# A change to a kernel

A Trainium2 kernel in raw Bass. Each change is traced through the code before it is run; then its result is given, and at the end why.

## The inputs

From the reference program:

~~~python
D_MODEL = 1024
BATCH = 1
SEQ = 512
DEPTH = 2
GDN_HEADS = 8
GDN_HEAD_DIM = 128
GDN_WIDTH = GDN_HEADS * GDN_HEAD_DIM
CONV_K = 4
GDN_CHUNK = 64
DSA_HEADS = 8
DSA_HEAD_DIM = 128
DSA_WIDTH = DSA_HEADS * DSA_HEAD_DIM
IDX_HEADS = 8
IDX_HEAD_DIM = 64
TOPK_MAX = 256
DSA_QBLK = 64
ROPE_THETA = 10000.0
FF_DIM = -(-8 * D_MODEL // (3 * 256)) * 256
NORM_EPS = 1e-6
IN_SIZES = (
    3 * GDN_WIDTH,
    GDN_WIDTH,
    GDN_HEADS,
    GDN_HEADS,
    3 * DSA_WIDTH,
    IDX_HEADS * IDX_HEAD_DIM,
    IDX_HEAD_DIM,
    IDX_HEADS,
    D_MODEL,
    D_MODEL,
)
IN_COLS = 3 * GDN_WIDTH + GDN_WIDTH + 2 * GDN_HEADS + 3 * DSA_WIDTH + IDX_HEADS * IDX_HEAD_DIM + IDX_HEAD_DIM + IDX_HEADS + 2 * D_MODEL
kernel_name = "hybrid_gdn_dsa_gated_block"
_drawn_inputs = setup_inputs
def setup_inputs(seed: int = 0) -> dict:
    key = jax.random.key(seed)
    ks = jax.random.split(key, 15)
    f32 = jnp.float32
    def normal(k, shape, scale):
        return jax.random.normal(k, shape, f32) * scale
    def gain(k, shape):
        return 1.0 + 0.02 * jax.random.normal(k, shape, f32)
    x = normal(ks[0], (BATCH, SEQ, D_MODEL), 1.0)
    norm_mix = gain(ks[1], (DEPTH, D_MODEL))
    w_in = normal(ks[2], (DEPTH, D_MODEL, IN_COLS), D_MODEL ** -0.5)
    conv_w = normal(ks[3], (DEPTH, CONV_K, 3 * GDN_WIDTH), CONV_K ** -0.5)
    a_log = jnp.log(jax.random.uniform(ks[4], (DEPTH, GDN_HEADS), f32, minval=1.0, maxval=16.0))
    dt = jnp.exp(jax.random.uniform(ks[5], (DEPTH, GDN_HEADS), f32, minval=math.log(1e-3), maxval=math.log(1e-1)))
    dt_bias = dt + jnp.log(-jnp.expm1(-dt))
    gdn_norm = gain(ks[6], (DEPTH, GDN_HEAD_DIM))
    w_out_gdn = normal(ks[7], (DEPTH, GDN_WIDTH, D_MODEL), GDN_WIDTH ** -0.5)
    w_out_dsa = normal(ks[8], (DEPTH, DSA_WIDTH, D_MODEL), DSA_WIDTH ** -0.5)
    w_o = normal(ks[9], (DEPTH, D_MODEL, D_MODEL), D_MODEL ** -0.5)
    norm_ffn = gain(ks[10], (DEPTH, D_MODEL))
    w_gate_up = normal(ks[11], (DEPTH, D_MODEL, 2 * FF_DIM), D_MODEL ** -0.5)
    w_down = normal(ks[12], (DEPTH, FF_DIM, D_MODEL), FF_DIM ** -0.5)
    norm_final = gain(ks[13], (D_MODEL,))
    return {"x": x, "norm_mix": norm_mix, "w_in": w_in, "conv_w": conv_w, "a_log": a_log,
            "dt_bias": dt_bias, "gdn_norm": gdn_norm, "w_out_gdn": w_out_gdn, "w_out_dsa": w_out_dsa,
            "w_o": w_o, "norm_ffn": norm_ffn, "w_gate_up": w_gate_up, "w_down": w_down,
            "norm_final": norm_final}
def setup_inputs(seed=0):
    import zlib
    import numpy as np
    out = dict(_drawn_inputs(seed))
    spreads = {}
    factors = {'gdn_norm': 4.998, 'norm_final': 7.504, 'norm_ffn': 3.983}
    for name, (base, spread) in spreads.items():
        noise = np.random.default_rng([zlib.crc32(name.encode()), seed]).standard_normal(out[name].shape)
        drawn = base * np.exp(spread * noise) if base else spread * noise
        out[name] = __import__('jax').numpy.asarray(drawn.astype(out[name].dtype))
    for name, factor in factors.items():
        out[name] = (out[name] * factor).astype(out[name].dtype)
    return out
~~~

## The kernel

This version passes the check below. Parts that the changes do not touch are left out, as marked.

~~~python
from contextlib import ExitStack
import numpy as np
import concourse.bass as bass
from concourse import mybir
P = 128
F32 = mybir.dt.float32
F32R = mybir.dt.float32r
ALU = mybir.AluOpType
ACT = mybir.ActivationFunctionType
DEPTH, SEQ, D = 2, 512, 1024
KD = D // P
NH, HD = 8, 128
NC = SEQ // P
# ... lines 14 to 33 left out
T_DOWN = KF
# ... lines 35 to 61 left out
Q = 32
# ... lines 63 to 71 left out
class Steps:
    def __init__(self, sem, names):
        self.sem, self.names = sem, names
        self.start = len(names) + 1
        self.at = {n: self.start + i + 1 for i, n in enumerate(names)}
        assert len(self.at) == len(names)
        self.cursor = 0
    def after(self, turn, name):
        return turn * len(self.names) + self.at[name]
    def done(self, turns):
        return turns * len(self.names) + self.start
    def step(self, name):
        assert self.names[self.cursor % len(self.names)] == name, (name, self.names[self.cursor % len(self.names)])
        self.cursor += 1
        return self.sem
def hybrid_trunk(nc, x_t, w_tiles, vecs_in, mats_in, rope_in, out_t):
    with ExitStack() as ctx:
# ... lines 89 to 91 left out
        def sb(name, shape, dt=F32, at=None):
            size = int(np.prod(shape)) * 4
            if at is None:
                at = place[0]
                place[0] += -(-size // 32) * 32
            return nc.alloc_sbuf_tensor_at(name, [P, *shape], dt, offset=at)
# ... lines 98 to 128 left out
        def slot(k):
            return X + k * ROW
# ... lines 131 to 136 left out
        un_hi = sb("un_hi", [KD, SEQ], F32R, at=slot(24))
        iq = sb("iq", [4, SEQ], at=slot(36))
        ik = sb("ik", [2, SEQ], at=slot(40))
        k_raw = sb("k_raw", [SEQ], at=slot(42))
        w_col = sb("w_col", [NC, IH], at=slot(42))
        ab_col = sb("ab_col", [NC, 16], at=slot(42) + 512)
        cos_r, sin_r, row_r = (sb(n, [SEQ], at=slot(48 + j)) for j, n in enumerate(("cos_r", "sin_r", "row_r")))
        nxt = slot(10)
# ... lines 145 to 153 left out
        z_other = sb("z_other", [NC, P], at=slot(54))
# ... lines 155 to 164 left out
        p_quad = sb("p_quad", [2 * NC, Q], at=nxt + 24 * ROW)
# ... lines 166 to 168 left out
        t_half = sb("t_half", [2 * NC, TOP], at=slot(51))
        tt_both = sb("tt_both", [2 * NC, P], at=nxt + 28 * ROW)
        tt = [tt_both[:, s * NC:(s + 1) * NC, :] for s in range(2)]
        WIDTH = 2 * NC * Q
        quads = sb("quads", [2 * WIDTH + TOP], at=slot(50))
        t_quad, tt_quad = (quads[:, j * WIDTH:(j + 1) * WIDTH].rearrange("p (i n) -> p i n", i=2 * NC) for j in range(2))
        q_d = per_head("q_d", 15)
        a_t = per_head("a_t", 16)
        qk_t = per_head("qk_t", 17)
# ... lines 178 to 191 stand in the diff
        mg_hi = sb("mg_hi", [KD, SEQ], F32R, at=sg0)
        ob_lo = sb("ob_lo", [NH, SEQ], F32R, at=ob0)
        oa_hi = sb("oa_hi", [NH, SEQ], F32R, at=rest0 + NH * ROW)
# ... lines 195 to 198 left out
        ahead_at = (slot(47), slot(50), slot(51))
        g_ahead = {m: sb(f"g_ahead{m}", [SEQ], at=at) for m, at in zip(AHEAD, ahead_at)}
        m_m = [sb(f"m_m{j}", [SEQ], at=front0 + (4 + j) * ROW) for j in range(2)]
        mid_hi = sb("mid_hi", [KF, SEQ], F32R, at=slot(0))
        mid_lo = sb("mid_lo", [KF, SEQ], F32R, at=slot(KF))
        f_tanh = [sb(f"f_tanh{j}", [SEQ], at=slot(2 * KF + j)) for j in range(2)]
        f_gate = [sb(f"f_gate{j}", [SEQ], at=slot(2 * KF + 2 + j)) for j in range(2)]
        f_mid = [sb(f"f_mid{j}", [SEQ], at=slot(2 * KF + 4 + j)) for j in range(2)]
        scale_ffn = sb("scale_ffn", [SEQ], at=slot(2 * KF + 6))
        bank = [ctx.enter_context(nc.psum_tensor(f"bank{b}", [P, SEQ], F32)) for b in range(8)]
        dense = bank[:2]
# ... lines 210 to 220 left out
        def chunks(t):
            return t[:, :].rearrange("p (c t) -> p c t", c=NC)
# ... lines 223 to 226 left out
        def quad(r):
            return slice(r * Q, (r + 1) * Q)
        def blocks_in(b, r, part):
            return b[quad(r), part * WIDTH:(part + 1) * WIDTH].rearrange("p (i n) -> p i n", i=2 * NC)
# ... lines 231 to 257 left out
        s_lo = sem_of("w_lo_done")
        s_tile = sem_of("half_tile_products_done")
        every_step = {"act": [], "dve": [], "pe": [], "pool": []}
        def steps(name, names):
            made = Steps(sem_of(name), names)
            every_step[name.rsplit("_", 1)[1]].append(made)
            return made
        ks = range(KD)
        qt4 = range(NC)
# ... lines 267 to 292 left out
        def turned(x, *which):
            return [f"{w}{x}" for w in which or ("ac", "as", "bc", "bs", "ra", "rb")]
# ... lines 295 to 306 left out
        STAGES = (["start", "kbT", "kk", "ot", "qk", "qt", "T0_"]
                  + [m for L in LOW for m in (f"P{L}_", f"Y{L}_", f"U{L}_")] + [f"P{LV[-1]}_", "vt", f"U{LV[-1]}_"]
                  + [m for c in range(NC) for m in (f"R{c}_", f"V{c}_", f"S{c}_", f"O{c}_") if m not in ("R0_", f"S{NC - 1}_")] + ["kt", "gb"])
# ... lines 310 to 316 left out
        def marks(st):
            if st in of_quads:
                return [f"{st}{r}" for r in range(P // Q)]
# ... lines 320 to 322 left out
        gdn_a = steps("gdn_act", two("kbT", "eg", "ztanh", "sqq") + ["qe"] + [f"P{L}_{r}" for L in QUADS for r in range(P // Q)]
                      + two("tmd") + [f"P{MID}_{h}_{s}" for h in range(2) for s in range(2)] + [f"ttd{r}" for r in reversed(range(P // Q))] + two(f"P{LV[-1]}_") + two("vb", *[f"{w}{c}_" for c in range(NC) for w in ("V", "osq")]) + ["osqrt"])
        gdn_v = steps("gdn_dve", two("at", "red") + ["turn"] + [m for j in range(SB - 1) for m in (f"col{j}", f"inv{j + 1}")]
                      + ["rows", "i0", "t0"] + two("qk") + [f"YU{L}_{r}" for L in QUADS for r in range(P // Q)]
                      + [f"Y{MID}_", f"U{MID}_1", f"U{MID}_0", "zact1"] + two(f"U{LV[-1]}_") + ["zact0"]
                      + [m for c in range(NC) for m in two(f"R{c}_", f"S{c}_") if m[:3] not in ("R0_", f"S{NC - 1}_")]
                      + ["ovar", "orinv"] + two("osc"))
        gdn_g = steps("gdn_pool", two("dg", f"mt{FIRST}_", "kbg", "qd", "qm"))
# ... lines 331 to 341 stand in the diff
        gate_a = steps("mergegate_act", [f"g{m}" for m in ks if m not in AHEAD])
        mrg_a = steps("merge_act", [f"hi{j}" for j in range(2)])
        mrg_v = steps("merge_dve", [m for j in range(2) for m in (f"g{j}", f"a{j}", f"b{j}", f"m{j}", f"lo{j}")])
        wo_v = steps("wo_dve", [f"h{m}" for m in ks])
# ... lines 346 to 353 left out
        def fill(early, levels, last, chunks_, tail):
# ... lines 355 to 358 left out
            weight.update(zip((f"P{LV[-1]}_", "vt", f"U{LV[-1]}_"), last))
            for c in range(NC):
                weight.update({f"{w}{c}_": n for w, n in zip("RVSO", chunks_)})
            weight.update(zip((f"V{NC - 1}_", f"O{NC - 1}_", "kt", "gb"), tail))
            return weight
        FILL_WEIGHT = {"mid": fill((12, 5, 4, 3, 3, 1, 34), (8, 9, 6, 3), (1, 2, 6), (7, 6, 5, 4), (6, 4, 6, 13)),
                       "last": fill((9, 4, 4, 3, 2, 1, 33), (8, 9, 9, 3), (1, 2, 6), (5, 5, 4, 4), (5, 12, 8, 0))}
        CONV_AT = {1: ("T0_", "T0_", "T0_", "P4_", "P4_"), 2: ("U4_", "U4_", "U4_", "P5_", "U5_"), 3: ("V0_", "V0_", "S0_", "O0_", "V1_"),
                   4: ("V1_", "V1_", "S1_", "O1_", "V2_"), 5: ("V2_", "V2_", "S2_", "O2_", "R3_"), 6: ("V3_", "V3_", "V3_")}
        SPOTS = STAGES
        def split_with(hd):
            return () if hd == NH - 1 else (hd, hd + 1) if hd == NH - 2 else (hd,)
        def dsa_tile(hd, m):
            return T0_DSA + 4 * hd + m + (len(AHEAD) if hd else 0)
        def kind_of(i):
            return "last" if i == PAIRS - 1 else "mid"
        class Plan:
            def __init__(self, kind):
                tiles = 4 + len(AHEAD) if kind == "last" else len(FR)
# ... lines 378 to 493 left out
        def _(act):
# ... lines 495 to 502 left out
            def tile_done(l, n):
                act.wait_ge(s_tile, 2 * (l * TILES + n + 1))
            def w_hi_after(l, n):
                w_hi_through(2 * (l * TILES + n) + LEAD)
            def copy(dst, src, scale=1.0):
                return nc.scalar.activation(dst, src, ACT.Copy, scale=scale)
# ... lines 509 to 514 left out
            def rms_hi(turn, *which):
                for k in which:
                    act.wait_ge(rms_v.sem, rms_v.after(turn, f"y{k}"))
                    copy(xn_hi[:, k, :], scaled_in(k)).then_inc(rms_a.step(f"hi{k}"), 1)
            def unscaled_hi(l, k):
                copy(un_hi[:, k, :], h[:, k, :], scale=vec(l, V_MIX + k)).then_inc(un_a.step(f"hi{k}"), 1)
            def swap(dst, src, block, rows):
                for b in range(0, rows, 2 * block):
                    nc.scalar.activation(dst[b:b + block, :], src[b + block:b + 2 * block, :], ACT.Copy)
                    last = nc.scalar.activation(dst[b + block:b + 2 * block, :], src[b:b + block, :], ACT.Copy)
                return last
            def index(l):
                tile_done(l, 0)
                w_hi_through(2 * l * TILES + RING - 1)
                copy(k_raw[:], bank[KEYS][:]).then_inc(idx_a.step("raw"), 1)
                act.wait_ge(rms_v.sem, rms_v.after(l, f"sum{KD - 3}"))
                def four_times(j, *groups):
                    for g in groups:
                        copy(bank[4 + j][g * IHH:(g + 1) * IHH, :], bank[KEYS][j * IHH:(j + 1) * IHH, :]).then_inc(idx_a.step(f"k{j}_{g}"), 1)
# ... lines 534 to 541 left out
                copy(row_r[:], bank[SPREAD][:]).then_inc(rms_a.step("row"), 1)
# ... lines 543 to 582 left out
            def front(l, i, m, during, split_next=True):
# ... lines 584 to 589 left out
                if n == "z":
# ... lines 591 to 594 left out
                    elif not during:
                        act.wait_ge(gdn_v.sem, gdn_v.done(l * PAIRS))
                    copy(z_of(i, s)[:], chunks(dense[j])).then_inc(front_a.step(f"raw{m}"), 1)
                else:
# ... lines 599 to 604 left out
                    copy(conv_acc[b][:], dense[j][:], scale=tap).then_inc(front_a.step(f"tap{m}"), 1)
# ... lines 606 to 610 left out
            def head_squares(l, i):
                t = l * PAIRS + i
                for s in range(2):
                    act.wait_ge(head_p.sem, head_p.after(t, f"kt{s}"))
                    for c in range(NC):
                        last = nc.scalar.activation(k_sq[s][:, c, :], chunks(bx[s])[:, c, :], ACT.Square, accum_out=rinv[:, s, 1, c:c + 1])
                    last.then_inc(head_a.step(f"sqk{s}"), 1)
            def head_gate(l, i, s):
                t = l * PAIRS + i
                act.wait_ge(head_p.sem, head_p.after(t, f"gb{s}"))
                for c in range(NC):
                    last = nc.scalar.activation(decay[s][:, c, :], chunks(by[s])[:, c, :], ACT.Relu, bias=hcol[:, s, 3, c:c + 1], scale=-1.0)
                last.then_inc(head_a.step(f"ga{s}"), 1)
            def head_rest(l, i):
# ... lines 625 to 628 left out
                for s in range(2):
                    act.wait_ge(head_a.sem, head_a.after(t, f"ga{s}"))
                    nc.scalar.activation(decay[s][:], decay[s][:], ACT.Exp, scale=-1.0).then_inc(head_a.step(f"exp{s}"), 1)
            def gdn(l, i, tile_of):
# ... lines 633 to 641 left out
                def evac(name, dst, src, scale=1.0):
                    for s in range(2):
                        act.wait_ge(gdn_p.sem, gdn_p.after(t, f"{name}{s}"))
                        rows = src[s] if len(src[s].shape) == 3 else chunks(src[s])
                        copy(dst[s][:], rows, scale=scale).then_inc(gdn_a.step(f"{name}{s}"), 1)
                evac("kbT", kbT, bz)
                front_tanh(l, i, 6)
                for s in range(2):
                    nc.scalar.activation(q_d[s][:], chunks(by[s]), ACT.Exp).then_inc(gdn_a.step(f"eg{s}"), 1)
# ... lines 651 to 654 left out
                for s in range(2):
                    act.wait_ge(front_a.sem, front_a.after(t, f"raw{MADE[s, 'z']}"))
                    act.wait_ge(tail_v.sem, tail_v.done(t))
# ... lines 658 to 660 left out
                for s in range(2):
                    act.wait_ge(gdn_p.sem, gdn_p.after(t, f"qt{s}"))
                    for c in range(NC):
                        last = nc.scalar.activation(k_b[s][:, c, :], chunks(by[s])[:, c, :], ACT.Square, accum_out=rinv[:, s, 0, c:c + 1])
                    last.then_inc(gdn_a.step(f"sqq{s}"), 1)
# ... lines 666 to 673 left out
                last = P // Q - 1
                for L in QUADS:
                    act.wait_ge(gdn_p.sem, gdn_p.after(t, f"P{L}_{last}"))
                    for r in range(P // Q):
                        copy(p_quad[quad(r), :, :], blocks_in(quad_bank[r], r, 0)).then_inc(gdn_a.step(f"P{L}_{r}"), 1)
# ... lines 679 to 681 left out
                for r in range(2):
                    act.wait_ge(gdn_v.sem, gdn_v.after(t, f"YU{MID - 1}_{r}"))
                    copy(t_half[quad(r), :, quad(r)], t_quad[quad(r), :, :]).then_inc(gdn_a.step(f"tmd{r}"), 1)
                act.wait_ge(gdn_p.sem, gdn_p.after(t, f"P{MID}_"))
                for h in range(2):
                    for s in range(2):
                        of_head = slice(s * NC, (s + 1) * NC)
                        copy(p_quad[quad(2 * h + 1), of_head, :], mid_out(h, s)[:, of_head, :]).then_inc(gdn_a.step(f"P{MID}_{h}_{s}"), 1)
                act.wait_ge(gdn_v.sem, gdn_v.after(t, f"YU{MID - 1}_{last}"))
                for r in reversed(range(P // Q)):
                    copy(tt_both[quad(r), :, quad(r)], tt_quad[quad(r), :, :]).then_inc(gdn_a.step(f"ttd{r}"), 1)
                stages(f"P{MID}_", f"Y{MID}_", f"U{MID}_")
                evac(f"P{LV[-1]}_", [x[TOP:, :, :TOP] for x in p1], [chunks(by[0])[:TOP, :, :TOP], chunks(by[1])[TOP:, :, :TOP]])
                stages(f"P{LV[-1]}_")
                for s in range(2):
                    act.wait_ge(gdn_p.sem, gdn_p.after(t, f"vt{s}"))
                    for c in range(NC):
                        last = copy(v_b[s][:, c, :], chunks(bx[s])[:, c, :], scale=hcol[:, s, 0, c:c + 1])
                    last.then_inc(gdn_a.step(f"vb{s}"), 1)
                stages("vt", f"U{LV[-1]}_")
                for c in range(NC):
                    for s in range(2):
                        act.wait_ge(gdn_p.sem, gdn_p.after(t, f"V{c}_{s}"))
                        copy(v_new[s][:], chunks(bx[s])[:, c, :]).then_inc(gdn_a.step(f"V{c}_{s}"), 1)
                    stages(*[m for m in (f"R{c}_", f"V{c}_", f"S{c}_") if m in STAGES])
                    for s in range(2):
                        act.wait_ge(gdn_p.sem, gdn_p.after(t, f"O{c}_{s}"))
                        nc.scalar.activation(o_sq[s][:, c, :], chunks(bz[s])[:, c, :], ACT.Square,
                                             accum_out=ocol[:, s, c:c + 1]).then_inc(gdn_a.step(f"osq{c}_{s}"), 1)
                    if c < NC - 1:
                        stages(f"O{c}_")
# ... lines 713 to 719 left out
                else:
                    stages(f"O{NC - 1}_", "kt")
            def dsa_front(l, hd, m, between=None):
                t = l * NH + hd
                tile = dsa_tile(hd, m)
                j = m % 2
                tile_done(l, tile)
                if m < 2:
                    x0, xs = ((dx0, dxs), (dx1, dxt))[m]
                    n = "qk"[m]
                    act.wait_ge(dsa_fv.sem, dsa_fv.done(t))
                    if hd == 0 and m == 1:
# ... lines 732 to 742 stand in the diff
                    between()
# ... lines 744 to 751 stand in the diff
                    nc.scalar.activation(s_m[q][:, :n], s_m[q][:, :n], ACT.Exp, bias=soft[:, 1, q:q + 1],
                                                   scale=HD ** -0.5, accum_out=soft[:, 2, q:q + 1]).then_inc(dsa_a.step(f"e{q}"), 1)
                for q in range(NC - 1):
                    exps(q)
                if ahead:
                    dsa_front(l, hd + 1, 0, between=lambda: exps(NC - 1))
                else:
                    exps(NC - 1)
                for q in qt4:
                    act.wait_ge(dsa_p.sem, dsa_p.after(t, f"T{q}"))
                    copy(p_t[q][:, :q + 1, :], chunks(bank[3 + q])[:, :q + 1, :]).then_inc(dsa_a.step(f"T{q}"), 1)
                    if q in (0, 2) and ahead:
                        dsa_front(l, hd + 1, 1 + q // 2)
                    if q == 2 and not ahead:
                        merge_gate(l, 0)
                act.wait_ge(dsa_p.sem, dsa_p.after(t, f"O{NC - 1}"))
                copy(o_b[:, hd, :], bank[7][:]).then_inc(dsa_a.step("o"), 1)
                for k in split_with(hd):
                    act.wait_ge(tail_v.sem, tail_v.done((l + 1) * PAIRS))
                    copy(oa_hi[:, k, :], o_a[:, k, :]).then_inc(split_a.step(f"a{k}"), 1)
                if ahead:
                    dsa_front(l, hd + 1, 3)
            def gate_ahead(l, i):
                n = T0_DSA + 4 + i
                t = (l + 1) * PAIRS - 1
                tile_done(l, n)
                act.wait_ge(gdn_p.sem, gdn_p.after(t, f"P{LV[-1]}_1"))
                nc.scalar.activation(g_ahead[AHEAD[i]][:], dense[i % 2][:], ACT.Tanh, scale=0.5).then_inc(ahead_a.step(f"g{AHEAD[i]}"), 1)
                w_hi_after(l, n)
            def merge_gate(l, m):
                n, jm = MERGE_AT[m, "g"], m % 2
                tile_done(l, n)
                w_hi_after(l, n)
                if m == 0:
                    act.wait_ge(dsa_fv.sem, dsa_fv.done((l + 1) * NH))
                act.wait_ge(mrg_v.sem, mrg_v.after(l * (KD // 2) + m // 2 - 1, f"b{jm}"))
                nc.scalar.activation(m_g[jm][:], bank[3 * jm][:], ACT.Tanh, scale=0.5).then_inc(gate_a.step(f"g{m}"), 1)
            def merge(l, i):
                t = l * (KD // 2) + i
                for jm in range(2):
# ... lines 792 to 798 left out
                    copy(mg_hi[:, m, :], m_m[jm][:]).then_inc(mrg_a.step(f"hi{jm}"), 1)
# ... lines 800 to 817 left out
            for l in range(DEPTH):
# ... lines 819 to 838 left out
                act.wait_ge(dsa_p.sem, dsa_p.done((l + 1) * NH))
                act.wait_ge(dsa_a.sem, dsa_a.done((l + 1) * NH))
                for k in ks:
                    copy(ob_hi[:, k, :], o_b[:, k, :]).then_inc(split_a.step(f"b{k}"), 1)
# ... lines 843 to 848 left out
                for m in ks:
# ... lines 850 to 853 left out
                    copy(xn_hi[:, m, :], h[:, m, :], scale=vec(l, V_FFN + m)).then_inc(nrm_a.step(f"hi{m}"), 1)
# ... lines 855 to 858 left out
                for i in range(KF // 2):
                    t = l * (KF // 2) + i
                    for j in range(2):
# ... lines 862 to 869 left out
                        copy(mid_hi[:, 2 * i + j, :], f_mid[j][:]).then_inc(ffn_a.step(f"hi{j}"), 1)
                only_hi(l, T0_DOWN, T_DOWN - 2)
                last = T0_DOWN + T_DOWN - 1
# ... lines 873 to 883 left out
        def _(dve):
            start_counts(dve, "dve")
            V = nc.vector
            def tile_done(l, n):
                dve.wait_ge(s_tile, 2 * (l * TILES + n + 1))
# ... lines 889 to 919 left out
            def index(l):
# ... lines 921 to 948 left out
                tt_(ab_col[:], chunks(bank[2])[:, :, IHD + IH:IHD + IH + 2 * NH], rstd.to_broadcast([P, NC, 2 * NH]), ALU.mult).then_inc(idx_v.step("ab_col"), 1)
# ... lines 950 to 1028 left out
            def no_blocks_yet(l):
                V.memset(tt_both[:], 0.0).then_inc(idx_v.step("ttz"), 1)
                V.memset(t_half[quad(0), :, quad(1)], 0.0).then_inc(idx_v.step("tz"), 1)
# ... lines 1032 to 1035 left out
            def front_start(l, i):
                ft = l * PAIRS + i
                if ft > 1:
                    dve.wait_ge(front_a.sem, front_a.done(ft - 1))
# ... lines 1040 to 1042 left out
            def front(l, i, m, what, during):
# ... lines 1044 to 1046 left out
                if what == "silu":
                    dve.wait_ge(front_a.sem, front_a.after(ft, f"tanh{m}"))
                    if during:
                        dve.wait_ge(gdn_p.sem, gdn_p.after(ft - 1, f"{ {'v': 'vt', 'k': 'qk', 'q': 'qt'}[n]}{s}"))
# ... lines 1051 to 1077 left out
            def head_columns(l, i):
# ... lines 1079 to 1081 left out
                if i > 0:
                    dve.wait_ge(gdn_v.sem, gdn_v.after(l * PAIRS + i - 1, f"S{NC - 2}_1"))
# ... lines 1084 to 1089 left out
            def head_keys(l, i):
# ... lines 1091 to 1096 left out
                for s in range(2):
                    tt_(k_b[s][:], chunks(bx[s]), over_free(fac[:, s, 0, :]), ALU.mult).then_inc(head_v.step(f"kb{s}"), 1)
            def head_decayed(l, i):
                for s in range(2):
                    tt_(k_dec[s][:], chunks(bx[s]), over_free(fac[:, s, 2, :]), ALU.mult).then_inc(head_v.step(f"kd{s}"), 1)
# ... lines 1102 to 1110 left out
            def gdn(l, i, tile_of):
                t = l * PAIRS + i
                plan = Plan(kind_of(i))
                first_round = sum(ROUNDS_OF_PAIR[:i])
                halves = [(r, what) for r in range(first_round, first_round + ROUNDS_OF_PAIR[i]) for what in ("max", "take")]
# ... lines 1116 to 1121 stand in the diff
                        for m, what in plan.steps.get(n, ()):
                            if what != "tanh":
# ... lines 1124 to 1129 stand in the diff
                    front_start(l, i + 1)
                front(l, i, 6, "silu", i > 0)
                for s in range(2):
                    dve.wait_ge(gdn_p.sem, gdn_p.after(t, f"kk{s}"))
                    dve.wait_ge(head_g.sem, head_g.after(t, f"dr{s}"))
                    tt_(a_t[s][:], chunks(bz[s]), decay[s][:], ALU.mult).then_inc(gdn_v.step(f"at{s}"), 1)
# ... lines 1136 to 1168 left out
                for s in range(2):
                    dve.wait_ge(gdn_p.sem, gdn_p.after(t, f"qk{s}"))
                    tt_(qk_t[s][:], chunks(bx[s]), decay[s][:], ALU.mult).then_inc(gdn_v.step(f"qk{s}"), 1)
                last = P // Q - 1
                for L in QUADS:
                    stages(f"P{L}_")
                    dve.wait_ge(gdn_p.sem, gdn_p.after(t, f"U{L}_{last}"))
# ... lines 1176 to 1182 left out
                V.tensor_scalar(t_half[quad(1), :, quad(0)], blocks_in(by[0], 1, 1), -1.0, None, ALU.mult).then_inc(gdn_v.step(f"Y{L}_"), 1)
                for h in (1, 0):
                    r = 2 * h
                    dve.wait_ge(gdn_p.sem, gdn_p.after(t, f"U{L}_{h}"))
                    V.tensor_scalar(tt_both[quad(r), :, quad(r + 1)], blocks_in(bz[h], r, 1), -1.0, None, ALU.mult).then_inc(gdn_v.step(f"U{L}_{h}"), 1)
# ... lines 1188 to 1191 left out
                for s, side in enumerate((slice(0, TOP), slice(TOP, P))):
                    dve.wait_ge(gdn_p.sem, gdn_p.after(t, f"U{L}_{s}"))
                    V.tensor_scalar(tt[s][:TOP, :, TOP:], chunks(bz[s])[side, :, TOP:], -1.0, None, ALU.mult).then_inc(gdn_v.step(f"U{L}_{s}"), 1)
                gate(t, 0)
                stages(f"U{L}_")
                for c in range(NC):
                    if c:
                        for s in range(2):
                            dve.wait_ge(gdn_p.sem, gdn_p.after(t, f"R{c}_{s}"))
                            tt_(v_b[s][:, c, :], v_b[s][:, c, :], chunks(by[s])[:, c, :], ALU.subtract).then_inc(gdn_v.step(f"R{c}_{s}"), 1)
                        stages(f"R{c}_")
                    stages(f"V{c}_")
                    if c < NC - 1:
                        for s in range(2):
                            dve.wait_ge(gdn_p.sem, gdn_p.after(t, f"S{c}_{s}"))
                            src = chunks(by[s])[:, c, :]
# ... lines 1208 to 1211 left out
                            ins.then_inc(gdn_v.step(f"S{c}_{s}"), 1)
                        stages(f"S{c}_")
                    if c < NC - 1:
                        stages(f"O{c}_")
# ... lines 1216 to 1229 left out
                for s in range(2):
                    tt_(o_s[s][:], chunks(bz[s]), over_free(ocol[:, s, :]), ALU.mult).then_inc(gdn_v.step(f"osc{s}"), 1)
                if i < PAIRS - 1:
                    head_decayed(l, i + 1)
                stages(f"O{NC - 1}_", "kt", "gb")
                if i == PAIRS - 1:
                    outputs(l, i)
            def dsa_front(l, hd, m):
                t = l * NH + hd
                if m < 2:
                    n = "qk"[m]
                    x0, xs, out = ((dx0, dxs, rq), (dx1, dxt, rk))[m]
                    dve.wait_ge(dsa_fa.sem, dsa_fa.after(t, f"xs{n}"))
                    if hd > 0:
                        dve.wait_ge(dsa_p.sem, dsa_p.after(t - 1, f"S{NC - 1}"))
                    rotary(dsa_fv, t, out[:], x0, xs, cos_a, sin_a, (f"c{n}", f"sn{n}", n))
# ... lines 1246 to 1251 stand in the diff
                def row_max(q):
                    n = (q + 1) * P
                    bias = mats[:, M_CNEG, :] if q == 0 else left[q][:]
                    dve.wait_ge(dsa_p.sem, dsa_p.after(t, f"S{q}"))
# ... lines 1256 to 1261 left out
                def shares(q):
                    n = (q + 1) * P
                    dve.wait_ge(dsa_a.sem, dsa_a.after(t, f"e{q}"))
# ... lines 1265 to 1270 left out
                row_max(NC - 1)
                for q in range(1, NC):
                    shares(q)
# ... lines 1274 to 1279 stand in the diff
            def split_low(l, w, k):
                hi, src, dst = {"a": (oa_hi, o_a, oa_lo), "b": (ob_hi, o_b, ob_lo)}[w]
                dve.wait_ge(split_a.sem, split_a.after(l, f"{w}{k}"))
                tt_(dst[:, k, :], src[:, k, :], hi[:, k, :].bitcast(F32), ALU.subtract).then_inc(split_v.step(f"{w}{k}"), 1)
            def merge(l, i):
                t = l * (KD // 2) + i
                for jm in range(2):
# ... lines 1287 to 1291 left out
                    tile_done(l, MERGE_AT[m, "a"])
                    tt_(m_a[jm][:], bank[3 * jm + 1][:], sg_a[:, m, :], ALU.mult).then_inc(mrg_v.step(f"a{jm}"), 1)
                    dve.wait_ge(mrg_v.sem, mrg_v.after(t, f"a{jm}"))
                    tile_done(l, MERGE_AT[m, "b"])
# ... lines 1296 to 1396 left out
        def _(pe):
            start_counts(pe, "pe")
            def mm(out, lhsT, rhs, start=True, stop=True):
                return nc.tensor.matmul(out, lhsT, rhs, start=start, stop=stop)
# ... lines 1401 to 1435 left out
            def token_squares(turn):
# ... lines 1437 to 1440 left out
                for tk in range(NC):
                    last = mm(bank[2][:, tk:tk + 1], squares[:, KD - 2, tk * P:(tk + 1) * P], ones[:, 0:1], False, tk == NC - 1)
                last.then_inc(rms_p.step("ss"), 1)
# ... lines 1444 to 1453 left out
            def spread(dst, col):
                for c in range(NC):
                    last = nc.tensor.transpose(chunks(dst)[:, c, :], col[:, c:c + 1].to_broadcast([P, P]), ident)
                return last
            def columns(dst, src):
                for c in range(NC):
                    last = nc.tensor.transpose(chunks(dst)[:, c, :], src[:, c, :], ident)
                return last
            def per_chunk(dst, lhsT, rhs):
                for c in range(NC):
                    last = mm(chunks(dst)[:, c, :], lhsT[:, c, :], rhs[:, c, :])
                return last
            def index(l, d):
# ... lines 1467 to 1484 left out
                columns(bank[2], chunks(k_raw)).then_inc(idx_p.step("w_tr"), 1)
# ... lines 1486 to 1516 left out
                mm(bank[7][:, 0:32], mats[:, M_INCL, :], small[:, 14, :])
                mm(bank[7][:, 32:64], ones, small[:, 14, :]).then_inc(idx_p.step("cum"), 1)
            def front(l, i, during):
                def bank_free(m):
# ... lines 1521 to 1527 left out
                    elif during and m == 0:
                        pe.wait_ge(front_v.sem, front_v.after(ft - 1, "t2_6"))
                    elif during:
# ... lines 1531 to 1539 left out
            def dsa_front(l, hd):
                def bank_free(m):
                    t = l * NH + hd
                    if m >= 2:
                        pe.wait_ge(dsa_fa.sem, dsa_fa.after(t, f"xs{'qk'[m - 2]}"))
                    elif hd == 0 and m == 0:
                        pe.wait_ge(front_v.sem, front_v.after((l + 1) * PAIRS - 1, "t2_6"))
                    elif hd == 0:
                        pe.wait_ge(front_a.sem, front_a.after((l + 1) * PAIRS - 1, "raw7"))
# ... lines 1549 to 1555 stand in the diff
                def bank_free(m):
# ... lines 1557 to 1563 stand in the diff
            def head_keys(l, i):
                t = l * PAIRS + i
                for s in range(2):
                    if i == 0:
# ... lines 1568 to 1571 left out
                    columns(bx[s], k_f[s]).then_inc(head_p.step(f"kt{s}"), 1)
# ... lines 1573 to 1577 left out
            def outputs(l, i):
                t = l * PAIRS + i
                for s in range(2):
# ... lines 1581 to 1583 left out
                    columns(by[s], o_s[s]).then_inc(tail_p.step(f"ot{s}"), 1)
            def gdn(l, i, d):
# ... lines 1586 to 1588 left out
                for s in range(2):
# ... lines 1590 to 1592 left out
                    columns(bz[s], k_b[s]).then_inc(gdn_p.step(f"kbT{s}"), 1)
# ... lines 1594 to 1606 left out
                for s in range(2):
# ... lines 1608 to 1610 left out
                    columns(by[s], q_f[s]).then_inc(gdn_p.step(f"qt{s}"), 1)
# ... lines 1612 to 1670 left out
                for s in range(2):
                    pe.wait_ge(front_v.sem, front_v.after(t, f"silu{MADE[s, 'v']}"))
                    columns(bx[s], v_f[s]).then_inc(gdn_p.step(f"vt{s}"), 1)
# ... lines 1674 to 1684 left out
                for c in range(NC):
                    if c:
                        for s in range(2):
                            pe.wait_ge(gdn_v.sem, gdn_v.after(t, f"S{c - 1}_{s}"))
                            mm(chunks(by[s])[:, c, :], kbg_t[s][:, c, :], state[s][(c - 1) % 2][:]).then_inc(gdn_p.step(f"R{c}_{s}"), 1)
                        d.issue(dense_after[f"R{c}_"])
                    for s in range(2):
# ... lines 1692 to 1696 left out
                        mm(chunks(bx[s])[:, c, :], tt[s][:, c, :], v_b[s][:, c, :]).then_inc(gdn_p.step(f"V{c}_{s}"), 1)
                    d.issue(dense_after[f"V{c}_"])
                    if c < NC - 1:
                        for s in range(2):
                            pe.wait_ge(gdn_a.sem, gdn_a.after(t, f"V{c}_{s}"))
                            mm(chunks(by[s])[:, c, :], k_dec[s][:, c, :], v_new[s][:]).then_inc(gdn_p.step(f"S{c}_{s}"), 1)
                        d.issue(dense_after[f"S{c}_"])
                    for s in range(2):
                        out = chunks(bz[s])[:, c, :]
                        if c:
                            pe.wait_ge(gdn_a.sem, gdn_a.after(t, f"osq{c - 1}_{s}"))
                            mm(out, q_d[s][:, c, :], state[s][(c - 1) % 2][:], True, False)
                        pe.wait_ge(gdn_a.sem, gdn_a.after(t, f"V{c}_{s}"))
                        mm(out, qk_t[s][:, c, :], v_new[s][:], c == 0, True).then_inc(gdn_p.step(f"O{c}_{s}"), 1)
                    d.issue(dense_after[f"O{c}_"])
# ... lines 1712 to 1717 left out
                    d.issue(dense_after["kt"])
                d.finish()
            def dsa(l, hd, d, last_head=False):
# ... lines 1721 to 1729 stand in the diff
                    n = (q + 1) * P
                    mm(bank[3 + q][:, :n], rq[:, q * P:(q + 1) * P], rk[:, :n]).then_inc(dsa_p.step(f"S{q}"), 1)
                    fill(8 if q < NC - 1 else 17, 2 if q < NC - 1 else 14)
                for q in qt4:
                    pe.wait_ge(dsa_v.sem, dsa_v.after(t, f"p{q}"))
                    for b in range(q + 1):
                        last = nc.tensor.transpose(chunks(bank[3 + q])[:, b, :], s_m[q][:, b * P:(b + 1) * P], ident)
# ... lines 1737 to 1744 stand in the diff
                    d.finish()
            for l in range(DEPTH):
                first_pair = front(l, 0, False)
# ... lines 1748 to 1756 left out
                for hd in range(NH - 1):
                    dsa(l, hd, dsa_front(l, hd + 1))
                def merge(i):
                    t = l * (KD // 2) + i
                    tiles = [x for x in MERGE_TILES if x[0] // 2 == i]
                    def bank_free(n):
                        m, what = tiles[n]
# ... lines 1764 to 1770 stand in the diff
                                else:
                                    pe.wait_ge(dsa_a.sem, dsa_a.done((l + 1) * NH))
                            else:
                                pe.wait_ge(gate_a.sem, gate_a.after(l, f"g{m - 2}"))
                        elif i > 0:
                            pe.wait_ge(mrg_v.sem, mrg_v.after(t - 1, f"{what}{jm}"))
                        elif n < 2:
                            pe.wait_ge(dsa_fa.sem, dsa_fa.done((l + 1) * NH))
                        else:
                            pe.wait_ge(dsa_a.sem, dsa_a.after((l + 1) * NH - 1, f"T{NC - 1}"))
# ... lines 1781 to 1821 left out
                for tk in range(NC):
# ... lines 1823 to 1827 left out
                    last = mm(bank[4][:, tk:tk + 1], squares_ffn[:, KD - 1, tokens], ones[:, 0:1], False, True)
                last.then_inc(nrm_p.step("ss"), 1)
# ... lines 1830 to 1852 left out
                pe.wait_ge(ffn_v.sem, ffn_v.done((l + 1) * (KF // 2)))
# ... lines 1854 to 1874 left out
def weight_tiles(w_in, w_out_gdn, w_out_dsa, w_o, w_gate_up, w_down):
# ... lines 1876 to 1883 left out
    for l in range(DEPTH):
        sizes = (gw, gw, gw, gw, NH, NH, gw, gw, gw, IH * IHD, IHD, IH, D, D)
        qa, ka, va, z, a, b, qb, kb, vb, qi, ki, wi, ga, gb = np.split(w_in[l], np.cumsum(sizes)[:-1], 1)
# ... lines 1887 to 1945 left out
~~~

## The check

Each version is built for the chip and then run in the instruction-level simulator with its race detector on. The run must end, and the outputs must be finite and agree with the reference within bounds. A version can fail by a data race, a semaphore race, a deadlock, NaN or inf, wrong values, a read of memory that it has not written, or a refusal by the build. The simulator fills memory that was never written with NaN and refuses most reads of bytes that still belong to an earlier tile. The race detector takes semaphore waits and drains, with what follows from them, as order. Queue order serves between TensorE's matmuls and transposes, except in the row-tile case below; on another engine it does not order a compute instruction's write after an earlier compute instruction's read, whatever the distance. It also counts as data races, when nothing orders them, two engines on one PSUM bank and 32-partition quadrant, reads included; two matmuls from different row tiles of one tiling mode into one bank and quadrant; and two Pool instructions in which different Q7 cores both read or both write the same 16 partitions, the cores being counted from each operand's start partition. A wait on an engine's compute instruction covers its earlier compute instructions. Most reads of SBUF or PSUM bytes last written under another tensor's name are refused, padding included.

## Change 1, to the kernel above

~~~diff
--- before.py
+++ after.py
@@ -178,14 +178,13 @@
         front0 = slot(8)
         dx0, dxs, dx1, dxt, rq, rk = (sb(n, [SEQ], at=front0 + j * ROW)
                                       for j, n in enumerate(("dx0", "dxs", "dx1", "dxt", "rq", "rk")))
-        dv = sb("dv", [SEQ], at=slot(52))
         d_tanh = sb("d_tanh", [SEQ], at=slot(53))
         sg0 = slot(14)
         ob0 = sg0 + KD * ROW
         rest0 = ob0 + NH * ROW
         sg_a = sb("sg_a", [KD, SEQ], at=sg0)
         o_b = sb("o_b", [NH, SEQ], at=ob0)
-        v_tok = sb("v_tok", [NC, P], at=slot(49))
+        v_tok = [sb(f"v_tok{j}", [NC, P], at=slot(at)) for j, at in enumerate((52, 49))]
         s_m = [sb(f"s_m{j}", [SEQ], at=rest0 + j * ROW) for j in range(NC)]
         p_t = [sb(f"p_t{j}", [NC, P], at=rest0 + (NC + j) * ROW) for j in range(NC)]
         oa_lo = sb("oa_lo", [NH, SEQ], F32R, at=slot(0))
@@ -331,11 +330,12 @@
         top_v = steps("topk_dve", [m for r in range(ROUNDS) for m in
                                    [f"max{r}_{t}" for t in TOPK_TILES] + [f"held{r}"] + [f"take{r}_{t}" for t in TOPK_TILES]])
         bias_v = steps("bias_dve", [f"bias{t}" for t in TOPK_TILES])
-        dsa_fa = steps("dsafront_act", ["xq", "xsq", "xk", "xsk", "xv", "ga"])
+        dsa_fa = steps("dsafront_act", ["xq", "xsq", "xk", "xsk", "ga"])
         dsa_fv = steps("dsafront_dve", ["cq", "snq", "q", "ck", "snk", "k", "ga"])
-        dsa_p = steps("dsa_pe", ["vt"] + [f"S{t}" for t in qt4] + [m for t in qt4 for m in (f"T{t}", f"O{t}")])
+        val_v = steps("values_dve", [f"vt{r}" for r in range(P // Q)])
+        dsa_p = steps("dsa_pe", [f"S{t}" for t in qt4] + [m for t in qt4 for m in (f"T{t}", f"O{t}")])
         dsa_v = steps("dsa_dve", ["go0", "m0", "n0", "go1", "m1", "n1", "go2", "m2", "n2", "i0", "p0", "go3", "m3", "n3", "i1", "p1", "i2", "p2", "i3", "p3"])
-        dsa_a = steps("dsa_act", ["vt"] + [f"e{t}" for t in qt4] + [f"T{t}" for t in qt4] + ["o"])
+        dsa_a = steps("dsa_act", [f"e{t}" for t in qt4] + [f"T{t}" for t in qt4] + ["o"])
         split_a = steps("split_act", [f"{w}{k}" for w in "ab" for k in ks])
         split_v = steps("split_dve", [f"{w}{k}" for w in "ab" for k in ks])
         ahead_a = steps("gatesahead_act", [f"g{m}" for m in AHEAD])
@@ -732,11 +732,7 @@
                         act.wait_ge(front_v.sem, front_v.after((l + 1) * PAIRS - 1, "silu6"))
                     copy(x0[:], dense[j][:]).then_inc(dsa_fa.step(f"x{n}"), 1)
                     swap(xs, dense[j], HD // 2, P).then_inc(dsa_fa.step(f"xs{n}"), 1)
-                elif m == 2:
-                    if hd > 0:
-                        act.wait_ge(dsa_p.sem, dsa_p.after(t - 1, "vt"))
-                    copy(dv[:], dense[j][:]).then_inc(dsa_fa.step("xv"), 1)
-                else:
+                elif m == 3:
                     act.wait_ge(dsa_fv.sem, dsa_fv.done(t))
                     nc.scalar.activation(d_tanh[:], dense[j][:], ACT.Tanh, scale=0.5).then_inc(dsa_fa.step("ga"), 1)
                 if between:
@@ -744,8 +740,6 @@
                 w_hi_after(l, tile)
             def dsa(l, hd, ahead):
                 t = l * NH + hd
-                act.wait_ge(dsa_p.sem, dsa_p.after(t, "vt"))
-                copy(v_tok[:], chunks(bank[2])).then_inc(dsa_a.step("vt"), 1)
                 def exps(q):
                     n = (q + 1) * P
                     act.wait_ge(dsa_v.sem, dsa_v.after(t, f"n{q}"))
@@ -1116,6 +1110,7 @@
                 topk_spots = (("U6_", "S0_", "R1_", "R2_", "R3_", "R3_", "R3_", "ovar") if tile_of is None
                               else ("P4_", "U4_", "U4_", "R1_", "R2_", "S2_", "R3_", "V3_"))
                 rotary_at = {"O0_": 0, "O1_": 1, "O3_": 3}
+                values_at = {"P5_": 0, "U5_": 1, "vt": 2, "U6_": 3}
                 topk_at = {n: [x for x, at in zip(halves, topk_spots) if at == n] for n in topk_spots}
                 def stages(*names):
                     for n in names:
@@ -1124,6 +1119,8 @@
                                 front(l, i + 1, m, what, True)
                         if tile_of and n in rotary_at:
                             tile_of(rotary_at[n])
+                        if tile_of and n in values_at:
+                            values(l, 0, values_at[n])
                         for x in topk_at.get(n, ()):
                             topk(l, *x)
                 if tile_of is None:
@@ -1246,6 +1243,15 @@
                 elif m == 3:
                     dve.wait_ge(dsa_fa.sem, dsa_fa.after(t, "ga"))
                     V.tensor_scalar(sg_a[:, hd, :], d_tanh[:], 0.5, 0.5, ALU.mult, ALU.add).then_inc(dsa_fv.step("ga"), 1)
+            def values(l, hd, *which):
+                t = l * NH + hd
+                tile_done(l, dsa_tile(hd, 2))
+                if t > 1:
+                    dve.wait_ge(dsa_p.sem, dsa_p.after(t - 2, f"O{NC - 1}"))
+                for r in which:
+                    for q in range(P // Q):
+                        last = V.transpose(v_tok[hd % 2][quad(q), :, quad(r)], chunks(dense[0])[quad(r), :, quad(q)])
+                    last.then_inc(val_v.step(f"vt{r}"), 1)
             def dsa(l, hd, ahead):
                 t = l * NH + hd
                 dve.wait_ge(bias_v.sem, bias_v.done(l + 1))
@@ -1274,6 +1280,7 @@
                 if ahead:
                     dsa_front(l, hd + 1, 0)
                     dsa_front(l, hd + 1, 1)
+                    values(l, hd + 1, *range(P // Q))
                     for k in split_with(hd):
                         split_low(l, "a", k)
                     dsa_front(l, hd + 1, 3)
@@ -1549,7 +1556,7 @@
                     elif hd == 1:
                         pe.wait_ge(ahead_a.sem, ahead_a.after(l, f"g{AHEAD[2 if m == 0 else 1]}"))
                     else:
-                        pe.wait_ge(dsa_fa.sem, dsa_fa.after(t - 1, ("xv", "ga")[m]))
+                        pe.wait_ge(*((dsa_fa.sem, dsa_fa.after(t - 1, "ga")) if m else (val_v.sem, val_v.done(t))))
                 return Dense(l, dsa_tile(hd, 0), 4, bank_free)
             def last_pair_front(l):
                 own = dsa_front(l, 0).bank_free
@@ -1557,7 +1564,7 @@
                     if m < 4:
                         own(m)
                     elif m < 6:
-                        pe.wait_ge(dsa_fa.sem, dsa_fa.after(l * NH, ("xv", "ga")[m - 4]))
+                        pe.wait_ge(*((dsa_fa.sem, dsa_fa.after(l * NH, "ga")) if m == 5 else (val_v.sem, val_v.done(l * NH + 1))))
                     else:
                         pe.wait_ge(ahead_a.sem, ahead_a.after(l, f"g{AHEAD[0]}"))
                 return Dense(l, T0_DSA, 4 + len(AHEAD), bank_free)
@@ -1721,9 +1728,6 @@
                 t = l * NH + hd
                 def fill(n, at_last_head=0):
                     d.issue(at_last_head if last_head else n)
-                pe.wait_ge(dsa_fa.sem, dsa_fa.after(t, "xv"))
-                pe.wait_ge(dsa_a.sem, dsa_a.done(t))
-                columns(bank[2], chunks(dv)).then_inc(dsa_p.step("vt"), 1)
                 pe.wait_ge(tail_v.sem, tail_v.done((l + 1) * PAIRS))
                 pe.wait_ge(dsa_fv.sem, dsa_fv.after(t, "k"))
                 for q in qt4:
@@ -1737,8 +1741,11 @@
                     last.then_inc(dsa_p.step(f"T{q}"), 1)
                     fill(8, 6)
                     pe.wait_ge(dsa_a.sem, dsa_a.after(t, f"T{q}"))
+                    if q == 0:
+                        pe.wait_ge(val_v.sem, val_v.done(t + 1))
+                        pe.wait_ge(dsa_a.sem, dsa_a.done(t))
                     for b in range(q + 1):
-                        last = mm(chunks(bank[7])[:, q, :], v_tok[:, b, :], p_t[q][:, b, :], b == 0, b == q)
+                        last = mm(chunks(bank[7])[:, q, :], v_tok[hd % 2][:, b, :], p_t[q][:, b, :], b == 0, b == q)
                     last.then_inc(dsa_p.step(f"O{q}"), 1)
                     fill(6 if q < NC - 1 else 0, (2, 1, 1, 0)[q])
                 if not last_head:
@@ -1764,7 +1771,7 @@
                         jm = m % 2
                         if what == "g":
                             if m == 0:
-                                pe.wait_ge(dsa_fa.sem, dsa_fa.done((l + 1) * NH))
+                                pe.wait_ge(val_v.sem, val_v.done((l + 1) * NH))
                             elif m - 2 in AHEAD:
                                 if m - 4 >= 0 and m - 4 not in AHEAD:
                                     pe.wait_ge(gate_a.sem, gate_a.after(l, f"g{m - 4}"))
~~~

### Trace

**Step 1, the hunks.**
- Buffers: `dv` (slot 52) goes. `v_tok` becomes two `[NC, P]` buffers, index 0 at slot 52 and index 1 at slot 49.
- Steps: `dsa_fa` loses `xv`, `dsa_p` and `dsa_a` lose `vt`, and `val_v` is new with `vt0..vt3`.
- ACT: the `dv` copy (m = 2) and the bank 2 to `v_tok` copy go, with their waits.
- DVE `gdn`: `values_at` maps P5_, U5_, vt, U6_ to blocks 0..3, and `stages` calls `values(l, 0, r)`.
- DVE: new `values`, four 32x32 transposes per r from `dense[0]`. `dsa` calls it for head hd+1.
- PE `dsa_front`, `last_pair_front`, `merge`: bank 0 waits move from `xv` (in `merge`, from `dsa_fa.done`) to `val_v`.
- PE `dsa`: the transpose into bank 2 and its two waits go. At q == 0 there are new waits, and `v_tok[hd % 2]` is read.

**Step 2, values.** The old path put `dense[0]` (head dim on partitions, 512 tokens) through `columns`, giving [token in chunk, chunk, dim]. The new line is `V.transpose(v_tok[hd % 2][quad(q), :, quad(r)], chunks(dense[0])[quad(r), :, quad(q)])`. For r=0, q=3, partitions 0-31 and tokens 96-127 of each chunk go to partitions 96-127, dims 0-31. Each side is [32, 4, 32], so the stream is four 32-element runs, one block per chunk. The Trainium skill says the Vector transpose works on independent 32x32 blocks, which gives `out[token, c, dim] = in[dim, c, token]`. The sixteen (q, r) pairs cover all 128 x 512 elements. m = 2 gives j = 0, so `dense[0]` is the right bank.

**Step 3, operand legality.** There is one PSUM input and one fp32 SBUF output. Vector may read PSUM, and the two-input quadrant hazard needs two SBUF inputs. Source and destination start in different quadrants. The kernel already shifts partitions on this engine: `tt[s][:TOP, :, TOP:]` takes rows 64-127 of `bz[1]` to rows 0-63. The Trainium skill does not say anything against a shifted transpose.

**Step 4, counts.** `start` = 5 and `after(t, "vt0")` = 4t+6. After turn t the count is 4t+9, which equals `done(t+1)` = 4(t+1)+5. Head t's product waits `done(t+1)`, so all four blocks are in. Each increment sits on the last of four transposes, and a wait on it covers the earlier ones. The name ends in `_dve`, so `steps` files it under "dve". Each layer makes 8 turns: head 0 in the last pair, heads 1..7 from `dsa` with `ahead`. `done((l+1)*NH)` in `merge` can be met.

**Step 5, could the order of `vt0..vt3` break `step`'s assert?** It needs `stages` on DVE to reach P5_, U5_, vt, U6_ in that order. U6_ is printed, after the U6 loop. The calls with P5_, U5_ and vt fall in lines left out (1188 to 1191). `STAGES` lists P5_, U5_, P6_, vt, U6_ in that order, so a call sequence following it satisfies the assert. The call for vt is unseen.

**Step 6, does DVE deadlock in the last pair?** `values` waits on tile T0_DSA+2. The "mid" weights sum to 62+26+9+15+22+22+36 = 192 for eight tiles, so a tile is 24 products. That reads the four level weights as P4, U4, P5, U5; lines 355 to 358 are left out. "last" accumulates weights 56, 64, 73, 82, 85, of 173 in all for seven tiles of 24 products (168), so tile 2 (through 72) is finished at P5_. Its `bank_free` waits only on `xsq` from ACT. DVE at P5_ therefore waits on work that PE issues without a further step from DVE.

Tile 4 (bank 0) starts at product 96. P6_, vt, U6_ and V0_ bring the weights to 86, 88, 94 and 99, which is 96 products after V0_, so it starts at S0_ and waits `val_v.done(l*NH+1)`. That needs DVE at U6_, and before it DVE waits only on `U6_1`, already issued by PE. No cycle.

**Step 7, later heads.** In `dsa` for hd, PE issues 8+8+8+17 = 41 products, then T0 49, O0 55, T1 63, O1 69, T2 77. Tile 2 starts at 48 and needs `xsq`, which ACT makes after the exps. Tile 3 starts at 72 and needs `xsk`, made after the `T0` copy. DVE reaches `values` after `shares(3)` and both rotaries, so PE's waits on `p{q}` are already served. `values` also waits `O3` of t-2, from an earlier call on PE. No cycle is found for hd = 0, 3 or 6.

**Step 8, bank 0 conflicts.** Is any other access to `dense[0]` free to overlap the transposes? ACT's `xsq` read precedes tile 2 by `bank_free`. The next writers are tile 4 of the last pair (waits `val_v.done(l*NH+1)`), head hd's tile 0 for hd ≥ 2 (waits `val_v.done(t)`, the previous head's four blocks) and merge gate 0 (waits `done((l+1)*NH)`). Head 1's tile 0 waits on the ahead gate whose tile 6 itself follows tile 4. Closed. Merge's n = 1 still waits `dsa_fa.done`, which covers bank 1.

**Step 9, `v_tok` reuse.** Head 2 writes index 0 after `dsa_p.after(0, "O3")`, the last read by head 0. Head 3 waits on head 1. At layer 1, t = 8 waits on O3 of 6 and, since NH is even, parity holds. t = 0 and 1 have no earlier readers.

**Step 10, other tenants of the slots.** `sin_r` and `f_mid[1]` lie at slot 49. `quads` is 576 floats from slot 50 and ends 256 bytes into slot 51; `d_tanh` starts at 53. Head 0's write to slot 52 comes behind tile 2's completion, the same condition under which ACT wrote `dv`. Head 1's write to slot 49 comes later than head 0's old write there. Head 7 is odd, so slot 49's last reader is the same as before. Placements in left-out lines cannot be checked.

**Step 11, removed waits.** `dsa_a.done(t)` guarded bank 2, and also came before S. The S products overwrite banks 3..6, which ACT's T copies read. PE waited `dsa_a.after(t, f"T{q}")` for every q of the previous head, so that holds. Bank 7's reader is ACT's "o" copy. The new q == 0 `dsa_a.done(t)` covers it, and so does the T0 wait. ACT's removed `vt` wait protected nothing else: `p_t` is rewritten after `T{q}`, which follows the previous head's O products on PE. For hd = 0, `tail_v.done` still precedes S.

**Step 12, weighing.** No fault is found in the printed lines. The riskiest new access is DVE's read of `dense[0]` spread over four stages of the last pair, closed by `val_v.done(l * NH + 1)` before tile 4. Remaining doubt lies in the unseen `stages` call for vt and unseen tenants of slot 52. The forecast is a pass.

Verdict before the run: it passes the check (chance of passing: 80 in 100).

### Result

The version passed the check. It also gave the right result on a Trainium2 chip.

## Why change 1 passed

A near version failed with a data race:

~~~text
PsumBankConflict: PSUM bank conflict (core 0): PE WRITE(bank0) and the earlier DVE READ(bank0) both use PSUM bank 0, partitions 0-31, and nothing orders them: the earlier instruction is DVE instruction #976 and engine PE is only synchronized with DVE instructions through #972.
Prior Instruction I-8757 : DVE StreamTranspose out=[dt.float32@v_tok1_173_set+49152:[[512, 32], [128, 4], [1, 32]]] in=[dt.float32@bank0_set+96:[[512, 32], [128, 4], [1, 32]]]  update:S[values_dve]++1
[cut]
~~~

From that version to this one:

~~~diff
--- before.py
+++ after.py
@@ -1772,5 +1772,5 @@
                         if what == "g":
                             if m == 0:
-                                pe.wait_ge(dsa_fa.sem, dsa_fa.done((l + 1) * NH))
+                                pe.wait_ge(val_v.sem, val_v.done((l + 1) * NH))
                             elif m - 2 in AHEAD:
                                 if m - 4 >= 0 and m - 4 not in AHEAD:
~~~

The easiest place to break is bank 0 at the last head. Before the change ACT read the value tile there, as `xv`. That read preceded `ga` on the same engine, so `dsa_fa.done((l + 1) * NH)` covered it. Now DVE reads bank 0 in `values`, and ACT's `ga` comes after nothing in it.

Merge gate 0 writes bank 0, read back from `bank[3 * jm]`. PE starts it early: with `last_head`, `dsa` issues 2 products after S0 (the call that hands it the merge tiles is in left-out lines), after the `k` wait, and before the q == 0 wait on `val_v`. The wait on `val_v` inside `bank_free` is therefore the only order for them: `pe.wait_ge(val_v.sem, val_v.done((l + 1) * NH))`.

The near version kept the `dsa_fa` wait. Its message names DVE #976, `v_tok1`, input offset 96 of bank 0, partitions 0-31: the r = 0, q = 3 transpose, which carries the `values_dve` increment. PE was ordered through #972, four instructions earlier, so likely just before that head's first transpose. The odd buffer and the wait that differs make head 7 likely.

The rule is the check's: two engines on one bank and quadrant must be ordered, reads included. The PSUM page says the same of the chip. The near version on a chip: not run.

The trace in hindsight. Step 8 decided it: it listed the next writers of bank 0 and named merge gate 0 with `done((l+1)*NH)`, the very line the near version lacks. At least two details are false, and neither of these changes the verdict. Step 7 says that ACT makes `xsq` after the exps: `dsa_front` copies `xq` and `xsq` before it calls `between()`, so `xsq` comes after the first three exps and before the last. Step 3 says that source and destination start in different quadrants: for the four pairs with q = r they start in the same one. Recounted: 192 = 8 x 24; the "last" weights 56, 64, 73, 82, 85, then 86, 88, 94; the products 41, 49, 55, 63, 69, 77.

Steps 5 and 6 lean on left-out lines: where DVE calls `stages` for P5_, U5_ and vt (the range 1188 to 1191 in step 5 is a guess, since 1176 to 1182 are left out as well), how the level weights are assigned, and what `gate(t, 0)` waits on, so "waits only on `U6_1`" was not shown. Step 10 could not see every tenant of slot 52. The pass settles these for the simulator, and the chip run gave the right result. Step 12 ranked the last pair's read above the merge gate, where the near version broke.

To carry over. When a PSUM bank's reader moves to another engine, check every later writer of that bank, in each loop that follows: a wait on the old reader's engine no longer covers the new read, unless the instruction it counts is itself ordered after that read.
